# A change to a kernel

A Trainium2 kernel in raw Bass. Each change is traced through the code before it is run; then its result is given, and at the end why.

## The inputs

From the reference program:

~~~python
D_MODEL = 1024
BATCH = 1
SEQ = 256
DEPTH = 2
MEM_LEN = 256
MIX_WIDTH = D_MODEL
NSA_WIDTH = MIX_WIDTH // 2
POOL_WIDTH = MIX_WIDTH - NSA_WIDTH
HEAD_DIM = 64
N_HEADS = NSA_WIDTH // HEAD_DIM
N_KV_HEADS = 2
GROUP = N_HEADS // N_KV_HEADS
KV_WIDTH = N_KV_HEADS * HEAD_DIM
ROPE_DIM = HEAD_DIM // 4
ROPE_THETA = 500000.0
CMP_LEN = 32
CMP_STRIDE = 16
CMP_HIDDEN = 256
SEL_BLOCK = 64
SEL_TOP_N = 16
N_LOCAL_BLOCKS = 2
WINDOW = 512
Q_BLOCK = 128
N_BRANCH = 3
POOL_WINDOWS = (2, 4, 8, 16)
N_POOL_GROUPS = len(POOL_WINDOWS)
POOL_GROUP = POOL_WIDTH // N_POOL_GROUPS
IN_WIDTH = NSA_WIDTH + 6 * KV_WIDTH + N_HEADS * N_BRANCH + POOL_WIDTH
X_HEADS = 4
X_HEAD_DIM = D_MODEL // X_HEADS
D_FF = 2816
N_EXPERTS = 8
TOP_K = 2
D_FF_EXPERT = 3584
N_DENSE = (DEPTH + 1) // 2
N_MOE = DEPTH // 2
EPS = 1e-6
kernel_name = "hybrid_nsa_pool_moe_block"
~~~

The reference program's inputs, by name, type and shape:

~~~text
x: float32 [1, 256, 1024]
mem: float32 [1, 256, 1024]
norm_mix: float32 [2, 1024]
w_in: float32 [2, 1024, 1816]
cmp_pe_k: float32 [2, 32, 64]
cmp_w1_k: float32 [2, 2048, 256]
cmp_b1_k: float32 [2, 256]
cmp_w2_k: float32 [2, 256, 64]
cmp_pe_v: float32 [2, 32, 64]
cmp_w1_v: float32 [2, 2048, 256]
cmp_b1_v: float32 [2, 256]
cmp_w2_v: float32 [2, 256, 64]
w_pool: float32 [2, 4, 128, 128]
pool_scale: float32 [2, 512]
w_out: float32 [2, 1024, 1024]
norm_x: float32 [2, 1024]
norm_mem: float32 [2, 1024]
wq_x: float32 [2, 1024, 1024]
wk_x: float32 [2, 1024, 1024]
wv_x: float32 [2, 1024, 1024]
wo_x: float32 [2, 1024, 1024]
norm_ffn: float32 [2, 1024]
ffn_wg: float32 [1, 1024, 2816]
ffn_wu: float32 [1, 1024, 2816]
ffn_wd: float32 [1, 2816, 1024]
moe_router: float32 [1, 1024, 8]
moe_wg: float32 [1, 8, 1024, 3584]
moe_wu: float32 [1, 8, 1024, 3584]
moe_wd: float32 [1, 8, 3584, 1024]
norm_final: float32 [1024]
~~~

## The kernel

This version passes the check below. Parts that the changes do not touch are left out, as marked.

~~~python
from contextlib import ExitStack
import numpy as np
import concourse.bass as bass
from concourse import mybir
F32 = mybir.dt.float32
F32R = mybir.dt.float32r
BF16 = mybir.dt.bfloat16
I32 = mybir.dt.int32
ALU = mybir.AluOpType
ACT = mybir.ActivationFunctionType
AX = mybir.AxisListType.X
P = 128
DEPTH, SEQ, D = 2, 256, 1024
NT = SEQ // P
KD = D // P
HEADS, HD, GRP = 8, 64, 4
NSA_W, POOL_W, IN_W = 512, 512, 1816
# ... lines 18 to 22 left out
E, MOE_STEP, MOE_STEPS = 8, 512, 7
CAP = 96
PIECE = 32
RING = 7
HALF = 3 * P
SMALL_CAP, QUART = 64, 256
SMALL_AT = (1, 3)
LAST_STATIC, N_SMALL = 5, 4
RANK_OF_ITEM = (0, 4, 1, 5, 2, 3)
DOWN_SLOT = (0, 1, 2, 0, 1, 2, 1)
NCOL = 17
# ... lines 34 to 43 left out
SMALL_W = _o
CONST = {}
_o = 0
for _n, _w in (("band", 4 * 384), ("ident", 128), ("below", 128), ("iota", 128), ("jlt", 64), ("cos", 32), ("sin", 32),
               ("cmp_mask", 128), ("causal", 256)):
# ... lines 49 to 55 stand in the diff
PER_LAYER = (LAYER_SPLITS + FF_FILLS[0], LAYER_SPLITS + FF_FILLS[1])
MOE_FILLS = (LAYER_SPLITS + PER_LAYER[0], LAYER_SPLITS + PER_LAYER[1], FF_FILLS[2])
MOE_USED = FF_FILLS
def build(nc, x_d, mem_d, wl_d, wf_d, wm_d, small_d, const_d, router_d, gfin_d, out_d):
    ctx = ExitStack()
    with ctx:
        base = 16512
        def at(name, off, shape, dt=F32):
            return nc.alloc_sbuf_tensor_at(name, [P] + shape, dt, offset=base + off)
        def sem(name):
            return ctx.enter_context(nc.semaphore(name))
        K = 1024
# ... lines 68 to 92 left out
        C = 192 * K
        small = at("small", C, [SMALL_W])
        const = at("const", C + 3360, [CONST_KEEP])
        o = C + 3360 + 4 * CONST_KEEP
        router = at("router", o, [KD, E]); o += 256
        ident_bf = at("ident_bf", o, [P], BF16); o += 256
        causal_bf = at("causal_bf", o, [256], BF16); o += 512
# ... lines 100 to 136 stand in the diff
        keys = at("keys", 28 * K, [NT, NCOL])
        combs = at("combs", 28 * K + 256, [NT, NCOL])
        items_i = at("items_i", 28 * K + 512, [NCOL + 2], I32)
        items_f = at("items_f", 28 * K + 640, [NCOL + 2])
        gfin = at("gfin", 24 * K, [D])
        xT = at("xT", 32 * K, [KD, SEQ])
        router_g = at("router_g", 40 * K, [KD, E])
        id_tmp = at("id_tmp", 41 * K, [P])
# ... lines 145 to 148 left out
        PS = ctx.enter_context(nc.psum_tensor("PS", [P, 8, 512], F32))
        def bank(i):
            return PS[:, i, :]
        def cst(n, a=0, b=None):
            off, w = CONST[n]
            return const[:, off + a:off + (w if b is None else b)]
# ... lines 155 to 157 left out
        ident = cst("ident")
        f32 = lambda ap: ap.bitcast(F32)
        def part(row, q):
            return row.rearrange("p (h q n) -> p q h n", h=2, q=2)[:, q]
# ... lines 162 to 173 left out
        w_used = [sem(f"w_used{i}") for i in range(3)]
# ... lines 175 to 197 left out
        x_half, f_ssq, f_ms, f_rstd = sem("x_half"), sem("f_ssq"), sem("f_ms"), sem("f_rstd")
# ... lines 199 to 202 left out
        xs_half, fT_done, fn_hi, fn_lo = sem("xs_half"), sem("fT_done"), sem("fn_hi"), sem("fn_lo")
        router_ready, lg_done, rv, r_exp, pos_done, items_ready = (sem("router_ready"), sem("lg_done"), sem("rv"), sem("r_exp"),
                                                                   sem("pos_done"), sem("items_ready"))
        xT_act, xT_dve, member_ready, gt_ready = sem("xT_act"), sem("xT_dve"), sem("member_ready"), sem("gt_ready")
# ... lines 207 to 209 left out
        oh_ready, gath_done, e_ready = sem("oh_ready"), sem("gath_done"), sem("e_ready")
        mt_done, ma_done = sem("mt_done"), sem("ma_done")
        md_moved = sem("md_moved")
# ... lines 213 to 220 stand in the diff
        def unit_probs(u):
            return (probs[0][:], probs[1][:], probs[0][:, 0:1024], probs[0][:, 1024:2048])[u]
        block = ctx.enter_context(nc.Block())
        @block.sync
        def _(sp):
            xr = x_d.rearrange("(t p) d -> p t d", p=P)
            i0, i1 = CONST["ident"][0], CONST["ident"][0] + P
# ... lines 228 to 242 left out
            for l in range(DEPTH):
# ... lines 244 to 256 left out
                if l < 1:
# ... lines 258 to 285 left out
                    sp.wait_ge(w_used[2], FF_FILLS[2])
# ... lines 287 to 291 left out
            def load_up(e, p):
                sp.dma_start(ring[p % RING][:].rearrange("p k n -> p (k n)"),
                             wm_d[bass.ds(e, 1), p // 2, p % 2, :, :].rearrange("o p n -> p (o n)")).then_inc(ring_in[p % RING], 16)
            def load_item(it, e, e_before, first=False, last=False):
                for p in range(RING if first else 0, 2 * MOE_STEPS):
                    kind = (p - RING) % 2
                    if last and p in (10, 12):
                        sp.wait_ge(w_used[2], it * MOE_STEPS + (MOE_USED[2] + (p - 10) // 2 + 1))
                        load_down(e, 3 + (p - 10) // 2)
# ... lines 301 to 308 stand in the diff
                        load_down(e_before, 5)
                    if p == 4:
                        sp.wait_ge(w_used[2], it * MOE_STEPS + (MOE_USED[2] - 2))
                        load_down(e_before, 6)
                        load_down(e, 0)
                    if p == 8 and not first:
                        sp.wait_ge(w_used[2], it * MOE_STEPS + MOE_USED[2])
                        load_down(e, 1)
                        load_down(e, 2)
                    if p in (10, 12) and not last:
                        sp.wait_ge(w_used[2], it * MOE_STEPS + (MOE_USED[2] + (p - 10) // 2 + 1))
# ... lines 320 to 337 left out
            n_items = sp.value_load(items_i[0:1, NCOL:NCOL + 1], min_val=E, max_val=2 * E)
            n_large = sp.value_load(items_i[0:1, NCOL + 1:NCOL + 2], min_val=E - N_SMALL, max_val=2 * E - N_SMALL)
            n_last = n_large + (N_SMALL - 1)
# ... lines 341 to 344 left out
            last = sp.value_load(items_i[0:1, bass.ds(n_last, 1)], min_val=0, max_val=E - 1)
# ... lines 346 to 351 left out
            for i, (t, hf) in enumerate(((0, 0), (0, 1), (1, 1))):
                sp.wait_ge(first_ready, i + 1)
                sp.dma_start(part(out_d[t * P:(t + 1) * P, :], hf), part(xs[:, t, :], hf)).then_inc(out_done, 16)
            sp.wait_ge(out_done, 16 * 2 * NT)
        @block.gpsimd
        def _(pool):
            pool.dma_start(small[:, 0:32], small_d[0, :, 0:32]).then_inc(gain_in, 16)
            pool.memset(stat[:, 2:4], -0.5).then_inc(consts_ready, 1)
            pool.memset(v_bd[:], 0.0).then_inc(consts_ready, 1)
            pool.wait_ge(consts_ready, 2)
            pool.wait_ge(second_in, 16)
            pool.dma_start(small[:, 32:SMALL_W], small_d[0, :, 32:SMALL_W]).then_inc(small_in, 16)
# ... lines 364 to 366 left out
            for l in range(DEPTH):
# ... lines 368 to 376 left out
                    pool.wait_ge(f_ms, l * 4 + 2 * t + 2)
                    nc.gpsimd.tensor_tensor(stat[:, 6 + t:7 + t], stat[:, 4 + t:5 + t], stat[:, 2:3], ALU.pow).then_inc(f_rstd, 1)
                if l < DEPTH - 1:
# ... lines 380 to 418 stand in the diff
                nc.gpsimd.tensor_tensor(part(xs[:, t, :], 0), part(x[:, t, :], 0), part(gfin[:], 0), ALU.mult).then_inc(xs_half, 1)
            pool.wait_ge(f_ms, DEPTH * 4 + 2)
            nc.gpsimd.tensor_tensor(stat[:, 6:8], stat[:, 4:6], stat[:, 2:4], ALU.pow).then_inc(f_rstd, 1)
        @block.scalar
        def _(act):
            def hi(slot, loads, n=4096, raw=None):
                act.wait_ge(w_in_ring[slot], loads * 16)
                nc.scalar.activation(whi[slot][:, 0:n], (raw or stage[slot])[:, 0:n], ACT.Copy).then_inc(w_hi[slot], 1)
            def squares(src, ready=None):
                for t in range(NT):
                    if ready is not None:
                        act.wait_ge(x_ready, ready + (t + 1))
# ... lines 431 to 676 left out
            def normed(t):
                act.wait_ge(f_rstd, NT + t + 1)
                nc.scalar.activation(x_normed[:, t, :], x[:, t, :], ACT.Copy, scale=stat[:, 6 + t:7 + t]).then_inc(fn_hi, 1)
# ... lines 680 to 684 left out
            nc.scalar.activation(xT[:, :, 0:P], PS[:, 0:2, :].rearrange("p b (k t) -> p (b k) t", k=4), ACT.Copy).then_inc(xT_act, 1)
            normed(0)
            half_square(1, 1, 1)
# ... lines 688 to 696 stand in the diff
                    return
                nc.scalar.activation(down_rows[0:CAP, :, 0:HALF], PS[0:CAP, 2:4, 0:HALF], ACT.Copy, scale=gate_slot[0:CAP, :])
                nc.scalar.activation(rows_raw[CAP:P], PS[CAP:P, 2:4, 0:HALF], ACT.Copy).then_inc(md_hi, 1)
                act.wait_ge(md_hi, n_read)
                for t in range(3):
                    act.dma_start(down_rows[t * PIECE:(t + 1) * PIECE, :, HALF:512], rows_raw[CAP:P, :, t * P:(t + 1) * P]).then_inc(md_moved, 16)
            def rest_of(n_moved):
                act.wait_ge(md_moved, n_moved)
                nc.scalar.activation(down_rows[0:CAP, :, HALF:512], down_rows[0:CAP, :, HALF:512], ACT.Copy, scale=gate_slot[0:CAP, :]).then_inc(md_hi, 1)
            def last_half(steps, hf):
                act.wait_ge(w_used[0], steps + (MOE_USED[0] + hf + 1))
                nc.scalar.activation(down_last[:, hf, :], bank(2 + hf)[:, 0:QUART], ACT.Copy).then_inc(md_hi, 2 - hf)
            def last_square(hf, t):
                act.wait_ge(x_half, DEPTH * 4 + 2 * hf + t + 1)
                nc.scalar.activation(part(junk[:, t, :], hf), part(x[:, t, :], hf), ACT.Square,
                                     accum_out=stat[:, 64 + 2 * hf + t:65 + 2 * hf + t]).then_inc(f_ssq, 1)
            def turned(n, small):
# ... lines 714 to 720 stand in the diff
                    begin = first and s == 0
                    if s == 0:
                        for b in range(2):
                            act.wait_ge(gath_done, it * 2 + (b + 1))
                            for k in range(4 * b, 4 * b + 4):
                                ins = nc.scalar.activation(e_in[:, k, 0:slots], bank(6 + b)[:, (k % 4) * P:(k % 4) * P + slots], ACT.Copy,
                                                           scale=sml("g_ffn", k, k + 1))
                            ins.then_inc(e_ready, 1)
                    if begin:
                        act.wait_ge(rv, RV_DIF)
# ... lines 731 to 739 stand in the diff
                    nc.scalar.activation(hid_tok[:, 0, 0:cols], bank(0)[:, 0:cols], ACT.Silu).then_inc(f_silu, 1)
                    if s == 1 and not first and not small_before:
                        rest_of(n_moved)
            item(0, False, False, first=True)
# ... lines 744 to 763 stand in the diff
                for t in range(NT):
                    last_square(hf, t)
            act.wait_ge(xs_half, 2 * NT + 2)
            act.wait_ge(f_rstd, DEPTH * NT + 1)
            nc.scalar.activation(part(xs[:, 1, :], 0), part(xs[:, 1, :], 0), ACT.Copy, scale=stat[:, 7:8]).then_inc(fin_ready, 1)
            act.wait_ge(fin_ready, 1)
            act.dma_start(part(out_d[P:2 * P, :], 0), part(xs[:, 1, :], 0)).then_inc(out_done, 16)
        @block.tensor
        def _(pe):
            mm = nc.tensor.matmul
# ... lines 774 to 800 left out
            def scores(l, u, br, tt):
# ... lines 802 to 804 left out
                for b in range(nb):
                    hb = 512 // nk
                    rows = mask.unsqueeze(1).to_broadcast([P, hb, nk])
                    mm(bank(b0 + b).rearrange("p (h n) -> p h n", h=hb), ident_bf[:], rows, start=True, stop=False,
                       skip_group_check=True)
                for i in range(HEADS):
                    h = (i % 2) * GRP + i // 2
                    rows, c = head(h)
                    b, o_ = divmod((i // 4 * 4 + i % 2 * 2 + i % 4 // 2 if u < 2 else h) * nk, 512)
# ... lines 814 to 868 left out
            def mix_part(l, c, t, ks, done=True):
                wh, wl = weights(c % 2, ZW)
                tok = slice(t * P, (t + 1) * P)
# ... lines 872 to 907 left out
            for l in range(DEPTH):
# ... lines 909 to 1115 left out
                if l < 1:
# ... lines 1117 to 1130 left out
                    def up(kind, t, first=False):
# ... lines 1132 to 1139 left out
                        for n in range(2):
                            for k in range(KD):
                                if first and kind == 0 and n == 0 and k % 4 == 0:
                                    pe.wait_ge(fn_lo, 2 + k // 4 + 1)
                                cols = slice(n * P, (n + 1) * P)
                                ins = pair_product(bank(2 * kind + n).rearrange("p (a n) -> p a n", a=2), wh[:, k, cols], wl[:, k, cols], pairB, k)
                        ins.then_inc(w_used[slot], 1)
                    def down(t, first=False, last=False):
# ... lines 1148 to 1154 left out
                        for tt in range(NT):
                            tok = slice(tt * P, (tt + 1) * P)
                            for hf in range(2):
                                cols = slice(hf * 512, (hf + 1) * 512)
# ... lines 1159 to 1196 left out
            pe.wait_ge(x_half, 7)
# ... lines 1198 to 1201 left out
            pe.wait_ge(x_half, 8)
# ... lines 1203 to 1211 left out
            mm(bank(4)[:, 24:32], ones_bf[:], member_bf[:, 0:E], start=False, stop=True, skip_group_check=True).then_inc(pos_done, 1)
            mm(bank(5)[:, 32:40], ones_bf[:], member_bf[:, 0:E], start=True, stop=False)
            mm(bank(5)[:, 32:40], ones_bf[:], member_bf[:, E:2 * E], start=False, stop=True).then_inc(pos_done, 1)
            keep_busy(6, 11)
            def gather(it, slots):
                pe.wait_ge(oh_ready, it + 1)
                for k in range(KD):
                    out, cols = bank(6 + k // 4)[:, (k % 4) * P:(k % 4) * P + slots], slice(k * P, (k + 1) * P)
                    for t in range(NT):
# ... lines 1221 to 1230 stand in the diff
                    ins = nc.tensor.transpose(bank(4)[:, c * P:(c + 1) * P], hid_tok[:, 1, c * P:(c + 1) * P], ident)
                ins.then_inc(mt_done, 1)
            def down_half(s, hf, start, stop):
                w, cols = down_ring[DOWN_SLOT[s]], hf * 512
                for c in range(4):
                    for t in range(3):
                        a = a_T[:, c * P + t * PIECE:c * P + (t + 1) * PIECE] if c < 3 else a_T[:, t * P + CAP:(t + 1) * P]
# ... lines 1238 to 1244 left out
            def down_small(s, q, start, stop, w=None):
                w = down_ring[DOWN_SLOT[s]] if w is None else w
                for i, (c, hh) in enumerate(((0, 0), (0, 1), (1, 0), (1, 1))):
                    for h in range(2):
                        for t in range(2):
                            rows, a0 = h * SMALL_CAP + t * PIECE, c * P + hh * SMALL_CAP + t * PIECE
# ... lines 1251 to 1266 left out
            def up_e(it, s, kind, first, small):
# ... lines 1268 to 1273 left out
                if not (first and s == 0):
                    pe.wait_ge(f_mul if kind else f_silu, n + FF_STEPS)
                w = ring[r]
                for k in range(KD):
                    if kind == 0 and s == 0 and k % 4 == 0:
                        pe.wait_ge(e_ready, it * 2 + (k // 4 + 1))
                    if small:
                        for h in range(2):
                            for t in range(2):
                                rows, toks = h * SMALL_CAP + t * PIECE, slice(t * PIECE, (t + 1) * PIECE)
# ... lines 1284 to 1286 left out
                    for t in range(3):
                        rows = slice(t * PIECE, (t + 1) * PIECE)
                        mm(bank(kind)[rows, 0:3 * P], e_in[:, k, rows], w[:, k, 0:3 * P], start=(k == 0), stop=(k == KD - 1),
                           skip_group_check=True)
                    for t in range(3):
                        ins = mm(bank(kind)[CAP:P, t * P:(t + 1) * P], e_in[:, k, t * PIECE:(t + 1) * PIECE], w[:, k, 3 * P:4 * P],
                                 start=(k == 0 and t == 0), stop=(k == KD - 1), skip_group_check=True)
                ins.then_inc(w_used[kind], 1)
            def item(it, small, small_before, n_read=None, first=False, last=False, slots_next=CAP):
                for s in range(MOE_STEPS):
                    n = it * MOE_STEPS + s
# ... lines 1298 to 1325 stand in the diff
                        pe.wait_ge(ma_done, steps)
                    down_small(6, hf, False, True, down_end[1]).then_inc(w_used[0], 1)
                def last_rows(hf):
                    pe.wait_ge(md_hi, n_items * 2 + hf)
                    for tt in range(NT):
                        for h in range(2):
                            rows = slice(h * SMALL_CAP, (h + 1) * SMALL_CAP)
                            ins = mm(bank(last_bank(hf, tt) + h)[:, 0:QUART], onehot_T[rows, tt * P:(tt + 1) * P], down_last[rows, hf, :],
                                     start=True, stop=True, skip_group_check=True)
# ... lines 1335 to 1341 stand in the diff
            gather(0, CAP)
            item(0, False, False, first=True, slots_next=SMALL_CAP)
            for it in range(1, LAST_STATIC):
                item(it, it in SMALL_AT, it - 1 in SMALL_AT, it * 2 - 1, slots_next=SMALL_CAP if it + 1 in SMALL_AT else CAP)
            pe.wait_ge(items_ready, 1)
            n_items = pe.value_load(items_i[0:1, NCOL:NCOL + 1], min_val=E, max_val=2 * E)
            with pe.If(n_items == E):
# ... lines 1349 to 1355 stand in the diff
                n_end = n_large + (N_SMALL - 2)
                with pe.Fori(LAST_STATIC, n_end) as it:
# ... lines 1358 to 1364 stand in the diff
            def lo(slot, fill, n=4096, raw=None):
                dve.wait_ge(w_hi[slot], fill)
                V.tensor_tensor(wlo[slot][:, 0:n], (raw or stage[slot])[:, 0:n], f32(whi[slot][:, 0:n]), ALU.subtract).then_inc(w_lo[slot], 1)
            def lo_layer(l, s):
                lo(s % 2, l * PER_LAYER[s % 2] + (s // 2 + 1), KD * ZW if s < 4 else 4096, third if s == 2 else None)
            def both_parts(b):
                return PS[:, b:b + 2, :].rearrange("p b (a n) -> p b n a", a=2)
            def norm_scale(src, n):
                dve.wait_ge(ssq_done, n)
                V.tensor_scalar(stat[:, 4:6], stat[:, 0:2], 1.0 / D, EPS, ALU.mult, ALU.add).then_inc(ms_done, 1)
# ... lines 1375 to 1444 left out
            def mix_lo(t, h, nth):
                dve.wait_ge(m_hi, nth)
                for k in range(4 * h, 4 * h + 4):
                    tok = slice(t * P, (t + 1) * P)
# ... lines 1449 to 1472 left out
            for l in range(DEPTH):
# ... lines 1474 to 1657 left out
                if l < 1:
# ... lines 1659 to 1665 left out
                    def norm_tile(t):
                        for h in range(2):
                            dve.wait_ge(fn_hi, 2 * t + h + 1)
                            for k in range(4 * h, 4 * h + 4):
                                tok = slice(t * P, (t + 1) * P)
# ... lines 1671 to 1724 left out
                    def mix_ms(t):
                        dve.wait_ge(m_ssq, NT + 2 * t + 1)
                        V.tensor_scalar(stat[:, 68 + t:69 + t], stat[:, 64 + 2 * t:65 + 2 * t], 1.0 / D, EPS, ALU.mult, ALU.add).then_inc(m_ms, 1)
# ... lines 1728 to 1745 left out
            def step(ins):
                ins.then_inc(rv, 1)
                n_rv[0] += 1
                dve.wait_ge(rv, n_rv[0])
            cross_add(1, 0, 0)
            dve.wait_ge(router_in, 16)
# ... lines 1752 to 1762 stand in the diff
            cross_add(1, 1, 0)
            first_ms(1, 1)
# ... lines 1765 to 1791 left out
            dve.wait_ge(pos_done, 1)
# ... lines 1793 to 1795 left out
            def first_onehots():
                for t in range(NT):
                    ins = V.tensor_scalar(onehot[:, t, 0:CAP], cst("iota", 0, CAP), 1.0, keys[:, t, 0:1], ALU.add, ALU.is_equal)
                return ins
            def onehots(it, nth):
                V.scalar_tensor_tensor(out=slot_row[:], in0=slot_step[:], scalar=is_small[:, bass.ds(it, 1)], in1=slot_large[:], op0=ALU.mult, op1=ALU.add) \
# ... lines 1802 to 1820 stand in the diff
            step(V.tensor_tensor(rt[:, 208:224], rt[:, 176:192], rt[:, 0:16], ALU.mult))
            V.tensor_reduce(v1, w0, AX, ALU.add)
            step(V.tensor_reduce(v2, w1_, AX, ALU.add))
# ... lines 1824 to 1835 stand in the diff
                step(V.reciprocal(g1, gsum))
                step(V.tensor_tensor(g2, g1, ex, ALU.mult))
# ... lines 1838 to 1844 stand in the diff
            along = lambda v: v.unsqueeze(1).to_broadcast([P, E, E])
            across = lambda v: v.unsqueeze(2).to_broadcast([P, E, E])
            rank, short, ov, ov3 = rt[:, 768:776], rt[:, 776:784], rt[:, 288:296], rt[:, 640:648]
            n_over, wanted = rt[:, 320:321], rt[:, 784:784 + len(RANK_OF_ITEM)]
            def order_of_experts():
                dve.wait_ge(pos_done, 2)
# ... lines 1851 to 1866 left out
            def items_of_experts():
# ... lines 1868 to 1912 left out
                step(V.tensor_tensor(tmp7, mine, iota8.unsqueeze(1).to_broadcast([P, n_st, E]), ALU.mult))
                V.tensor_reduce(items_f[:, n_st:n_st + E], tmp, AX, ALU.add)
                V.tensor_reduce(items_f[:, 0:n_st], tmp7, AX, ALU.add)
                V.memset(is_small[:], 0.0)
                V.tensor_scalar(items_f[:, NCOL:NCOL + 1], n_all, float(E), None, ALU.add)
                step(V.tensor_scalar(items_f[:, NCOL + 1:NCOL + 2], n_all, float(E - N_SMALL), None, ALU.add))
                V.tensor_copy(items_i[:], items_f[:])
# ... lines 1920 to 1942 stand in the diff
                    if first and s == 0:
                        rest_of_routing()
# ... lines 1945 to 1990 stand in the diff
            V.tensor_scalar(stat[:, 68:70], stat[:, 64:66], 1.0 / D, EPS, ALU.mult, ALU.add).then_inc(f_ms, 1)
            dve.wait_ge(gfin_in, 16)
            def last_gain(t):
                dve.wait_ge(x_half, DEPTH * 4 + 2 + t + 1)
                V.tensor_tensor(part(xs[:, t, :], 1), part(x[:, t, :], 1), part(gfin[:], 1), ALU.mult).then_inc(x_half, 1)
# ... lines 1996 to 2003 left out
            V.tensor_scalar(part(xs[:, 0, :], 0), part(xs[:, 0, :], 0), stat[:, 6:7], None, ALU.mult).then_inc(first_ready, 1)
            dve.wait_ge(x_half, DEPTH * 4 + 6)
            V.tensor_scalar(part(xs[:, 0, :], 1), part(xs[:, 0, :], 1), stat[:, 6:7], None, ALU.mult).then_inc(first_ready, 1)
            V.tensor_scalar(part(xs[:, 1, :], 1), part(xs[:, 1, :], 1), stat[:, 7:8], None, ALU.mult).then_inc(first_ready, 1)
def layouts(inputs):
# ... lines 2009 to 2013 left out
    cols = np.concatenate([q, kv(2), kv(4), kv(0), kv(1), kv(3), kv(5), np.arange(o2, o3), np.arange(o3, IN_W)])
# ... lines 2015 to 2035 left out
    small = np.zeros((DEPTH, P, SMALL_W), f)
    def put(n, v):
        o, w = SMALL[n]
        small[:, :, o:o + w] = v.reshape(DEPTH, P, w)
# ... lines 2040 to 2051 left out
def constants():
    f = np.float32
    c = np.zeros((P, CONST_W), f)
    def put(n, v):
        o, w = CONST[n]
        c[:, o:o + w] = np.broadcast_to(v, (P, w))
# ... lines 2058 to 2069 left out
    tok = np.arange(SEQ).reshape(NT, P)
# ... lines 2071 to 2094 left out
~~~

## The check

Each version is built for the chip and then run in the instruction-level simulator with its race detector on. The run must end, and the outputs must be finite and agree with the reference within bounds. A version can fail by a data race, a semaphore race, a deadlock, NaN or inf, wrong values, a read of memory that it has not written, or a refusal by the build. The simulator fills memory that was never written with NaN and refuses most reads of bytes that still belong to an earlier tile.

## Change 1, to the kernel above

~~~diff
--- before.py
+++ after.py
@@ -49,7 +49,7 @@
     CONST[_n] = (_o, _w)
     _o += _w
 CONST_W = _o
-RV_DIF = 18
+RV_DIF = 15
 CONST_KEEP = CONST["causal"][0]
 LAYER_SPLITS = 7
 FF_FILLS = (FF_STEPS - 1, FF_STEPS, FF_STEPS + 1)
@@ -100,37 +100,28 @@
         stat = at("stat", o, [80]); o += 320
         gates = at("gates", o, [NT, 24]); o += 192
         k_cmp_T = at("k_cmp_T", o, [16]); o += 64
-        v_bd = at("v_bd", o, [2, 256]); o += 2048
+        v_bd = at("v_bd", o, [2, 256]); v_bd_at = o; o += 2048
         fold = at("fold", o, [2, 32]); o += 256
         hid = at("hid", T + 48384, [2, 2, 2 * N_CMP])
         hid_pre = z[:, 0, 0:256]
-        MOE = 32 * K
-        hid_tok = at("hid_tok", MOE, [2, 3 * P])
-        a_T = at("a_T", MOE + 4096, [3 * P])
-        down_rows, rows_raw = at("down_rows", MOE + 8192, [2, 512]), at("rows_raw", MOE + 12288, [2, HALF])
+        hid_tok = at("hid_tok", 20 * K, [2, 3 * P])
+        a_T = at("a_T", v_bd_at, [3 * P])
+        down_rows, rows_raw = at("down_rows", 8 * K, [2, 512]), at("rows_raw", 12 * K, [2, HALF])
         down_ring = [at(f"down{i}", T + i * 16 * K, [4, D]) for i in range(3)]
         down_end = [at(f"down_end{i}", o_, [4, D]) for i, o_ in enumerate((48 * K, 96 * K))]
-        down_last = at("down_last", MOE + 8192, [2, QUART])
+        down_last = at("down_last", 20 * K, [2, QUART])
         onehot, onehot_T = at("onehot", 29 * K + 512, [NT, P], F32R), at("onehot_T", 30 * K + 512, [SEQ])
         x_normed = at("x_normed", C + 1312, [NT, D])
-        slot_large, slot_step, slot_row = (at(n, 20 * K + 512 * i, [P]) for i, n in enumerate(("slot_large", "slot_step", "slot_row")))
-        is_small, tok_times, row_base, row_used = (at(n, 22 * K + 96 * i, [NCOL])
-                                                   for i, n in enumerate(("is_small", "tok_times", "row_base", "row_used")))
-        upper = at("upper", 22 * K + 512, [1])
-        sums = nc.dram_tensor("sums", (SEQ + P, D), F32, kind="Internal").ap()
-        info_tok = at("info_tok", 28 * K + 768, [NT, 4])
-        info_next = at("info_next", 28 * K + 800, [4])
-        row_f = at("row_f", 28 * K + 832, [1])
-        put_next, put_now = (at(n, 28 * K + 896 + 32 * i, [1], I32) for i, n in enumerate(("put_next", "put_now")))
-        pool_step = at("pool_step", 28 * K + 992, [1])
-        tok_id, spare, spare_neg = stat[:, 72:74], stat[:, 74:75], stat[:, 75:76]
+        slot_large, slot_step, slot_row = (at(n, o_, [P]) for n, o_ in (("slot_large", C + 160), ("slot_step", C + 672), ("slot_row", 23 * K)))
+        is_small = at("is_small", 23 * K + 512, [NCOL])
+        gate_tok = at("gate_tok", 28 * K + 768, [NT])
         gate_slot = stat[:, 62:63]
         rstd_mix = stat[:, 70:72]
         f_sil, f_act = at("f_sil", 16 * K, [512]), at("f_act", 18 * K, [512])
         f_hi, f_lo = at("f_hi", 20 * K, [2, SEQ], F32R), at("f_lo", 22 * K, [2, SEQ], F32R)
         f_hi_last, f_lo_last = at("f_hi_last", 24 * K, [2, SEQ], F32R), at("f_lo_last", 26 * K, [2, SEQ], F32R)
         e_in = at("e_in", 16 * K, [KD, P])
-        ring = [at(f"ring{i}", o_, [KD, MOE_STEP]) for i, o_ in enumerate((48 * K, 96 * K, 64 * K, 80 * K, 112 * K, 128 * K, 0))]
+        ring = [at(f"ring{i}", o_, [KD, MOE_STEP]) for i, o_ in enumerate((48 * K, 96 * K, 64 * K, 80 * K, 112 * K, 128 * K, 32 * K))]
         p_cmp = at("p_cmp", T + 18688, [16, 32])
         l_cmp = at("l_cmp", T + 47360, [16, 16])
         rt = at("rt", 24 * K, [1024])
@@ -213,8 +204,8 @@
         md_hi, ohT_done, ohT_ready, sc_done = sem("md_hi"), sem("ohT_done"), sem("ohT_ready"), sem("sc_done")
         slot_done = sem("slot_done")
         exp_table, s_half, nm_half, exps_half = sem("exp_table"), sem("s_half"), sem("nm_half"), sem("exps_half")
-        fin_ready, put_done, sums_in = sem("fin_ready"), sem("put_done"), sem("sums_in")
-        info_done, put_ready, row_done = sem("info_done"), sem("put_ready"), sem("row_done")
+        fin_ready, scat_done, scat_added = sem("fin_ready"), sem("scat_done"), sem("scat_added")
+        info_done, gate_ready = sem("info_done"), sem("gate_ready")
         first_ready = sem("first_ready")
         att_steps = [(0, 0), (0, 1), (1, 0), (1, 1), None, (2, 0), (3, 0)]
         units = [(0, 1), (1, 1), (0, 0), (1, 0)]
@@ -301,8 +292,7 @@
                     sp.wait_ge(w_used[kind], it * MOE_STEPS + ((p - RING) // 2 + 1 + MOE_USED[kind]))
                     load_up(e, p)
                     if first and p == 8:
-                        sp.wait_ge(fn_hi, 2 * NT + NT)
-                        sp.wait_ge(put_done, 32)
+                        sp.wait_ge(pos_done, 2)
                         load_up(e, 6)
                     if p == 0:
                         sp.wait_ge(w_used[2], it * MOE_STEPS + (MOE_USED[2] - 4))
@@ -380,39 +370,8 @@
                     pool.wait_ge(fn_hi, 4)
                     pool.wait_ge(fn_lo, 4)
                     pool.dma_start(small[:], small_d[l + 1]).then_inc(small_in, 16)
-            pool.wait_ge(x_half, 8)
-            for t in range(NT):
-                pool.dma_start(sums[t * P:(t + 1) * P, :], x[:, t, :]).then_inc(put_done, 16)
-            def put(it, small_before):
-                pool.drain()
-                pool.wait_ge(md_hi, it * 2)
-                pool.wait_ge(put_ready, it)
-                pool.wait_ge(put_done, it * 16 + 16)
-                nc.gpsimd.tensor_tensor(pool_step[:], stat[:, 2:3], stat[:, 3:4], ALU.mult)
-                if small_before:
-                    pool.indirect_dma_start(out=sums.rearrange("r (h n) -> (r h) n", h=2), out_offset=bass.IndirectOffsetOnAxis(ap=put_now[:], axis=0),
-                                            in_=down_rows[:, 0, :], in_offset=None, compute_op=ALU.add).then_inc(put_done, 16)
-                else:
-                    pool.indirect_dma_start(out=sums, out_offset=bass.IndirectOffsetOnAxis(ap=put_now[0:CAP, :], axis=0),
-                                            in_=down_rows[0:CAP].rearrange("p b n -> p (b n)"), in_offset=None,
-                                            compute_op=ALU.add).then_inc(put_done, 16)
             pool.wait_ge(items_ready, 1)
             pool.dma_start(gfin[:], gfin_d.partition_broadcast(P)).then_inc(gfin_in, 16)
-            n_items = pool.value_load(items_i[0:1, NCOL:NCOL + 1], min_val=E, max_val=2 * E)
-            for it in range(1, LAST_STATIC):
-                put(it, it - 1 in SMALL_AT)
-            n_large = pool.value_load(items_i[0:1, NCOL + 1:NCOL + 2], min_val=E - N_SMALL, max_val=2 * E - N_SMALL)
-            n_last = n_large + (N_SMALL - 1)
-            n_end = n_large + (N_SMALL - 2)
-            with pool.Fori(LAST_STATIC, n_end) as it:
-                put(it, False)
-            put(n_end, False)
-            put(n_last, True)
-            pool.drain()
-            pool.wait_ge(put_done, n_items * 16 + 16)
-            pool.wait_ge(w_used[1], n_items * MOE_STEPS + MOE_USED[1])
-            nc.gpsimd.tensor_tensor(pool_step[:], stat[:, 2:3], stat[:, 3:4], ALU.mult)
-            pool.dma_start(x[:], sums[0:SEQ, :].rearrange("(t p) d -> p t d", p=P)).then_inc(sums_in, 16)
             pool.wait_ge(gfin_in, 16)
             for t in range(NT):
                 pool.wait_ge(x_half, DEPTH * 4 + t + 1)
@@ -688,9 +647,10 @@
             act.wait_ge(fT_done, 7)
             nc.scalar.activation(xT[:, 0:4, P:2 * P], bank(2).rearrange("p (k t) -> p k t", k=4), ACT.Copy).then_inc(xT_act, 1)
             normed(1)
-            def rows_of(it, small_before, n_read):
-                act.wait_ge(put_ready, it)
-                act.wait_ge(put_done, it * 16 + 16)
+            def rows_of(it, small_before, n_read, n_scat):
+                act.wait_ge(gate_ready, it)
+                if n_scat is not None:
+                    act.wait_ge(scat_done, n_scat)
                 if small_before:
                     nc.scalar.activation(down_rows[:, 0, :].rearrange("p (q n) -> p q n", q=2), PS[:, 2:4, 0:QUART], ACT.Copy,
                                          scale=gate_slot).then_inc(md_hi, 2)
@@ -714,7 +674,7 @@
                 cols = QUART if small else HALF
                 act.wait_ge(mt_done, n)
                 nc.scalar.activation(a_T[:, 0:cols], bank(4)[:, 0:cols], ACT.Copy).then_inc(ma_done, 1)
-            def item(it, small, small_before, n_read=None, n_moved=None, first=False):
+            def item(it, small, small_before, n_read=None, n_moved=None, first=False, n_scat=None, last=False):
                 cols, slots = (QUART, SMALL_CAP) if small else (HALF, CAP)
                 for s in range(MOE_STEPS):
                     n = it * MOE_STEPS + s
@@ -731,9 +691,14 @@
                         nc.scalar.activation(rt[:, 260:262], rt[:, 258:260], ACT.Exp).then_inc(r_exp, 1)
                     else:
                         turned(n, small if s else small_before)
+                        if s == 5:
+                            if not last:
+                                act.wait_ge(gate_ready, it + 1)
+                            act.wait_ge(ohT_done, it + 1)
+                            nc.scalar.activation(onehot_T[:], bank(5)[:, P:P + SEQ], ACT.Copy).then_inc(ohT_ready, 1)
                         if s == 1 and not first:
                             act.wait_ge(w_used[2], it * MOE_STEPS + MOE_USED[2])
-                            rows_of(it, small_before, n_read)
+                            rows_of(it, small_before, n_read, n_scat)
                     act.wait_ge(w_used[0], n + (MOE_USED[0] + 1))
                     if not begin:
                         act.wait_ge(f_mul, n + FF_STEPS)
@@ -744,20 +709,17 @@
             act.wait_ge(items_ready, 1)
             n_items = act.value_load(items_i[0:1, NCOL:NCOL + 1], min_val=E, max_val=2 * E)
             for it in range(1, LAST_STATIC):
-                item(it, it in SMALL_AT, it - 1 in SMALL_AT, it * 2 - 1, 48 * sum(i not in SMALL_AT for i in range(it)))
+                item(it, it in SMALL_AT, it - 1 in SMALL_AT, it * 2 - 1, 48 * sum(i not in SMALL_AT for i in range(it)),
+                     n_scat=2 * (it - 1) if it > 1 else None)
             n_large = act.value_load(items_i[0:1, NCOL + 1:NCOL + 2], min_val=E - N_SMALL, max_val=2 * E - N_SMALL)
             n_last = n_large + (N_SMALL - 1)
             n_end = n_large + (N_SMALL - 2)
             with act.Fori(LAST_STATIC, n_end) as it:
-                item(it, False, False, it * 2 - 1, (it - len(SMALL_AT)) * 48)
-            item(n_end, True, False, n_large * 2 + 3, n_large * 48)
-            item(n_last, True, True, n_large * 2 + 5)
+                item(it, False, False, it * 2 - 1, (it - len(SMALL_AT)) * 48, n_scat=it * 2 - 2)
+            item(n_end, True, False, n_large * 2 + 3, n_large * 48, n_scat=n_large * 2 + 2)
+            item(n_last, True, True, n_large * 2 + 5, n_scat=n_large * 2 + 4, last=True)
             steps = n_items * MOE_STEPS
             turned(steps, True)
-            act.wait_ge(ohT_done, 1)
-            nc.scalar.activation(onehot_T[:], bank(5)[:, 0:SEQ], ACT.Copy).then_inc(ohT_ready, 1)
-            act.wait_ge(put_ready, n_items)
-            act.wait_ge(put_done, n_items * 16 + 16)
             for hf in range(2):
                 last_half(steps, hf)
             for hf in range(2):
@@ -1221,10 +1183,29 @@
                         ins = mm(out, x_normed[:, t, cols], f32(onehot[:, t, 0:slots]), start=(t == 0), stop=(t == NT - 1))
                     if k % 4 == 3:
                         ins.then_inc(gath_done, 1)
-            def info(cols):
+            def slots_turned(it, last):
+                pe.wait_ge(gt_ready, it + 1)
+                if not last:
+                    for t in range(NT):
+                        ins = mm(bank(5)[:, 0:1], f32(onehot[:, t, :]), gate_tok[:, t:t + 1], start=(t == 0), stop=(t == NT - 1))
+                    ins.then_inc(info_done, 1)
                 for t in range(NT):
-                    ins = mm(bank(5)[:, cols], f32(onehot[:, t, :]), info_tok[:, t, cols], start=(t == 0), stop=(t == NT - 1))
-                ins.then_inc(info_done, 1)
+                    ins = nc.tensor.transpose(bank(5)[:, (t + 1) * P:(t + 2) * P], f32(onehot[:, t, :]), ident)
+                ins.then_inc(ohT_done, 1)
+            def scatter(it, t, small_before, n_added):
+                if t == 0:
+                    pe.wait_ge(md_hi, it * 2)
+                    pe.wait_ge(ohT_ready, it)
+                else:
+                    pe.wait_ge(scat_added, n_added)
+                tok = slice(t * P, (t + 1) * P)
+                for h in range(2):
+                    if small_before:
+                        rows = slice(h * SMALL_CAP, (h + 1) * SMALL_CAP)
+                        ins = mm(bank(6 + h), onehot_T[rows, tok], down_rows[rows, 0, :], start=True, stop=True)
+                    else:
+                        ins = mm(bank(6 + h), onehot_T[0:CAP, tok], down_rows[0:CAP, h, :], start=True, stop=True)
+                ins.then_inc(scat_done, 1)
             def turn(n, small):
                 pe.wait_ge(f_mul, n + (FF_STEPS + 1))
                 for c in range(2 if small else 3):
@@ -1298,28 +1279,21 @@
                     begin = first and s == 0
                     for kind in range(2):
                         up_e(it, s, kind, first, small)
-                    if begin:
-                        pe.wait_ge(gt_ready, 1)
-                        info(slice(0, 3))
+                    if s in (3, 4) and not first:
+                        scatter(it, s - 3, small_before, n_read)
+                    if s == 4:
+                        slots_turned(it, last)
                     if s == MOE_STEPS - 1 and not last:
+                        if not first:
+                            pe.wait_ge(scat_added, it * 2)
                         gather(it + 1, slots_next)
                     if not begin:
                         if s == 1 and not first:
                             pe.wait_ge(md_hi, n_read)
                         down_e(it if s else it - 1, (s - 1) % MOE_STEPS, n - 1, small if s else small_before, last)
                     turn(n, small)
-                    if first and s == 1:
-                        pe.wait_ge(gt_ready, 2)
-                        info(slice(3, 4))
-                    if s == 3:
-                        pe.wait_ge(oh_ready, it + 2)
-                        info(slice(0, 4))
-            def tail(n_items):
+            def tail(n_items, n_added):
                 steps = n_items * MOE_STEPS
-                pe.wait_ge(oh_ready, n_items + 2)
-                for t in range(NT):
-                    ins = nc.tensor.transpose(bank(5)[:, t * P:(t + 1) * P], f32(onehot[:, t, :]), ident)
-                ins.then_inc(ohT_done, 1)
                 def last_down(hf):
                     if hf == 0:
                         pe.wait_ge(end_landed[1], end_count[1])
@@ -1335,7 +1309,8 @@
                         ins.then_inc(sc_done, 1)
                 last_down(0)
                 last_down(1)
-                pe.wait_ge(ohT_ready, 1)
+                pe.wait_ge(ohT_ready, n_items)
+                pe.wait_ge(scat_added, n_added)
                 for hf in range(2):
                     last_rows(hf)
             pe.wait_ge(fn_hi, NT + 2 * NT)
@@ -1349,7 +1324,7 @@
                 item(LAST_STATIC, False, False, LAST_STATIC * 2 - 1, slots_next=SMALL_CAP)
                 item(E - 2, True, False, E * 2 - 5, slots_next=SMALL_CAP)
                 item(E - 1, True, True, E * 2 - 3, last=True)
-                tail(E)
+                tail(E, 2 * E - 2)
             with pe.If(n_items > E):
                 n_large = pe.value_load(items_i[0:1, NCOL + 1:NCOL + 2], min_val=E - N_SMALL, max_val=2 * E - N_SMALL)
                 n_last = n_large + (N_SMALL - 1)
@@ -1358,7 +1333,7 @@
                     item(it, False, False, it * 2 - 1)
                 item(n_end, True, False, n_large * 2 + 3, slots_next=SMALL_CAP)
                 item(n_last, True, True, n_large * 2 + 5, last=True)
-                tail(n_items)
+                tail(n_items, n_large * 2 + 6)
         @block.vector
         def _(dve):
             V = nc.vector
@@ -1752,11 +1727,6 @@
             V.tensor_copy(below_bf[:], cst("below"))
             V.memset(ones_bf[:], 1.0)
             V.tensor_tensor(router_g[:], router[:], sml("g_ffn").unsqueeze(2).to_broadcast([P, KD, E]), ALU.mult).then_inc(router_ready, 1)
-            step(V.tensor_tensor(id_tmp[:], ident, cst("iota"), ALU.mult))
-            step(V.tensor_reduce(tok_id[:, 0:1], id_tmp[:], AX, ALU.add))
-            V.tensor_scalar(tok_id[:, 1:2], tok_id[:, 0:1], float(P), None, ALU.add)
-            V.tensor_scalar(spare, tok_id[:, 0:1], float(SEQ), None, ALU.add)
-            step(V.tensor_scalar(spare_neg, tok_id[:, 0:1], -1.0, -float(SEQ), ALU.mult, ALU.add))
             cross_add(1, 0, 1)
             first_ms(1, 0)
             second_ms(1, 0)
@@ -1802,19 +1772,14 @@
                     .then_inc(slot_done, 1)
                 dve.wait_ge(slot_done, nth)
                 for t in range(NT):
-                    V.tensor_scalar(onehot[:, t, :], slot_row[:], keys[:, t, bass.ds(it, 1)], None, ALU.is_equal)
-                V.tensor_scalar(info_tok[:, :, 2], tok_id, tok_times[:, bass.ds(it, 1)], None, ALU.mult)
-            def first_slots():
-                V.scalar_tensor_tensor(out=row_f[:], in0=info_next[:, 1:2], scalar=spare_neg, in1=info_next[:, 0:1], op0=ALU.mult, op1=ALU.add) \
-                    .then_inc(row_done, 1)
-            def slots_of(it):
-                V.scalar_tensor_tensor(out=row_f[:], in0=info_next[:, 1:2], scalar=row_used[:, bass.ds(it, 1)], in1=info_next[:, 2:3],
-                                       op0=ALU.mult, op1=ALU.add).then_inc(row_done, 1)
-            def gate_of(it, ready=None):
-                V.tensor_copy(info_tok[:, :, 3:4], combs[:, :, bass.ds(it, 1)]).then_inc(ready or gt_ready, 1)
+                    ins = V.tensor_scalar(onehot[:, t, :], slot_row[:], keys[:, t, bass.ds(it, 1)], None, ALU.is_equal)
+                ins.then_inc(oh_ready, 1)
+            def gate_of(it):
+                V.tensor_copy(gate_tok[:].unsqueeze(2), combs[:, :, bass.ds(it, 1)]).then_inc(gt_ready, 1)
+            def add_rows(n, t):
+                dve.wait_ge(scat_done, n)
+                V.tensor_tensor(x[:, t, :], x[:, t, :], PS[:, 6:8, :].rearrange("p b n -> p (b n)"), ALU.add).then_inc(scat_added, 1)
             first_onehots().then_inc(oh_ready, 1)
-            V.tensor_copy(info_tok[:, :, 0], tok_id)
-            V.memset(info_tok[:, :, 1:3], 1.0).then_inc(gt_ready, 1)
             V.tensor_scalar(rt[:, 160:176], rt[:, 144:160], 0.0, None, ALU.is_equal)
             step(V.tensor_scalar(rt[:, 176:192], rt[:, 144:160], 1.0, None, ALU.is_equal))
             V.tensor_tensor(rt[:, 192:208], rt[:, 160:176], rt[:, 0:16], ALU.mult)
@@ -1824,12 +1789,6 @@
             step(V.tensor_tensor(dif, v2, v1, ALU.subtract))
             assert n_rv[0] == RV_DIF
             def rest_of_routing():
-                dve.wait_ge(info_done, 1)
-                V.tensor_copy(info_next[:, 0:3], bank(5)[:, 0:3]).then_inc(row_done, 1)
-                dve.wait_ge(row_done, 1)
-                first_slots()
-                dve.wait_ge(row_done, 2)
-                V.tensor_scalar(put_now[:], row_f[:], spare, None, ALU.add)
                 dve.wait_ge(r_exp, 1)
                 gsum, g1, g2 = rt[:, 264:266], rt[:, 266:268], rt[:, 268:270]
                 step(V.tensor_scalar(gsum, ex, 1.0, None, ALU.add))
@@ -1838,7 +1797,6 @@
                 V.tensor_tensor(w0, m0, g1.unsqueeze(2).to_broadcast([P, NT, E]), ALU.mult)
                 step(V.tensor_tensor(w1_, m1, g2.unsqueeze(2).to_broadcast([P, NT, E]), ALU.mult))
                 step(V.tensor_tensor(combs[:, :, 0:E], w0, w1_, ALU.add))
-                gate_of(0)
             def square(c):
                 return rt[:, c:c + 64].rearrange("p (j e) -> p j e", e=E)
             iota8 = cst("iota", 0, E)
@@ -1920,23 +1878,17 @@
                 for i in SMALL_AT:
                     V.memset(is_small[:, i:i + 1], 1.0)
                 V.tensor_copy(is_small[:, n_st:n_st + E], both)
-                V.tensor_scalar(upper[:], tok_id[:, 0:1], float(SMALL_CAP) - 0.5, None, ALU.is_gt)
                 V.tensor_scalar(slot_large[:, 0:CAP], cst("iota", 0, CAP), 1.0, None, ALU.add)
                 V.memset(slot_large[:, CAP:P], -4.0 * SEQ)
                 V.memset(slot_step[:, 0:SMALL_CAP], 0.0)
                 V.memset(slot_step[:, SMALL_CAP:CAP], -float(SMALL_CAP))
-                step(V.tensor_scalar(slot_step[:, CAP:P], cst("iota", CAP, P), 4.0 * SEQ + 1 - SMALL_CAP, None, ALU.add))
-                V.tensor_scalar(tok_times[:], is_small[:], 1.0, None, ALU.add)
-                step(V.tensor_scalar(row_base[:], is_small[:], float(SEQ), None, ALU.mult))
-                step(V.tensor_scalar(row_base[:], row_base[:], spare, None, ALU.add))
-                V.scalar_tensor_tensor(out=row_used[:], in0=is_small[:], scalar=upper[:], in1=row_base[:], op0=ALU.mult, op1=ALU.subtract) \
-                    .then_inc(items_ready, 1)
+                V.tensor_scalar(slot_step[:, CAP:P], cst("iota", CAP, P), 4.0 * SEQ + 1 - SMALL_CAP, None, ALU.add).then_inc(items_ready, 1)
                 dve.wait_ge(items_ready, 1)
             def multiply(n, cols):
                 dve.wait_ge(f_silu, n + (FF_STEPS + 1))
                 dve.wait_ge(w_used[1], n + (MOE_USED[1] + 1))
                 V.tensor_tensor(hid_tok[:, 1, 0:cols], bank(1)[:, 0:cols], hid_tok[:, 0, 0:cols], ALU.mult).then_inc(f_mul, 1)
-            def item(it, small, first=False):
+            def item(it, small, n_scat=None, first=False, last=False):
                 for s in range(MOE_STEPS):
                     n = it * MOE_STEPS + s
                     multiply(n, QUART if small else HALF)
@@ -1945,46 +1897,35 @@
                         order_of_experts()
                     if first and s == 1:
                         items_of_experts()
-                    if first and s == 2:
-                        dve.wait_ge(info_done, 2)
-                        V.tensor_copy(gate_slot, bank(5)[:, 3:4]).then_inc(put_ready, 1)
-                    if s == 2:
+                    if s == 3:
                         if not first:
-                            dve.wait_ge(put_done, it * 16 + 32)
-                            V.tensor_copy(put_now[:], put_next[:])
-                            V.tensor_copy(gate_slot, info_next[:, 3:4]).then_inc(put_ready, 1)
-                        dve.wait_ge(info_done, it + 2)
-                        onehots(it + 1, it + 1)
-                        gate_of(it + 1, oh_ready)
+                            add_rows(n_scat, 0)
+                        gate_of(it)
                     if s == 4:
-                        dve.wait_ge(info_done, it + 3)
-                        V.tensor_copy(info_next[:], bank(5)[:, 0:4]).then_inc(row_done, 1)
-                        dve.wait_ge(row_done, it * 2 + 3)
-                        slots_of(it + 1)
-                        dve.wait_ge(row_done, it * 2 + 4)
-                        V.tensor_scalar(put_next[:], row_f[:], row_base[:, bass.ds(it + 1, 1)], None, ALU.add)
+                        if not first:
+                            add_rows(it * 2, 1)
+                        if not last:
+                            dve.wait_ge(info_done, it + 1)
+                            V.tensor_copy(gate_slot, bank(5)[:, 0:1]).then_inc(gate_ready, 1)
+                            dve.wait_ge(ohT_done, it + 1)
+                            onehots(it + 1, it + 1)
             item(0, False, first=True)
             for it in range(1, LAST_STATIC):
-                item(it, it in SMALL_AT)
+                item(it, it in SMALL_AT, it * 2 - 1)
             n_items = dve.value_load(items_i[0:1, NCOL:NCOL + 1], min_val=E, max_val=2 * E)
             n_large = dve.value_load(items_i[0:1, NCOL + 1:NCOL + 2], min_val=E - N_SMALL, max_val=2 * E - N_SMALL)
             n_last = n_large + (N_SMALL - 1)
             n_end = n_large + (N_SMALL - 2)
             with dve.Fori(LAST_STATIC, n_end) as it:
-                item(it, False)
-            item(n_end, True)
-            item(n_last, True)
-            dve.wait_ge(put_done, n_items * 16 + 16)
-            onehots(n_last, n_items + 1)
-            gate_of(n_last, oh_ready)
+                item(it, False, it * 2 - 1)
+            item(n_end, True, n_large * 2 + 3)
+            item(n_last, True, n_large * 2 + 5, last=True)
             def last_add(hf):
                 for t in range(NT):
                     dve.wait_ge(sc_done, 4 + (2 * hf + t + 1))
                     V.scalar_tensor_tensor(out=part(x[:, t, :], hf), in0=PS[:, last_bank(hf, t):last_bank(hf, t) + 2, 0:QUART],
-                                           scalar=info_tok[:, t, 3:4], in1=part(x[:, t, :], hf),
+                                           scalar=gate_tok[:, t:t + 1], in1=part(x[:, t, :], hf),
                                            op0=ALU.mult, op1=ALU.add).then_inc(x_half, 1)
-            dve.wait_ge(sums_in, 16)
-            dve.wait_ge(oh_ready, n_items + 2)
             for hf in range(2):
                 last_add(hf)
             dve.wait_ge(f_ssq, DEPTH * 4 + NT)
~~~

### Trace

1. Hunks in order.
- RV_DIF goes 18→15.
- Addresses: hid_tok 20K, a_T on v_bd, down_rows 8K, rows_raw 12K, down_last 20K, slot_large and slot_step in `small`, slot_row 23K, is_small after it, gate_tok new, ring6 from 0 to 32K. The DRAM `sums` is dropped.
- Semaphores: scat_done, scat_added and gate_ready replace put_done, sums_in, put_ready and row_done.
- SP: the ring6 load now waits pos_done 2.
- Pool: all puts and the reload of x are removed.
- Act: rows_of waits on gate_ready and scat_done, and onehot_T is copied at s==5.
- PE: slots_turned (bank 5) and scatter (banks 6, 7) are added, and the tail waits are changed.
- DVE: the tok_id work is removed; add_rows is added, and gate_of and onehots are rescheduled.

2. RV_DIF. The diff removes exactly three `step(` calls before `assert n_rv[0] == RV_DIF` (id_tmp, tok_id, spare_neg). 18-3=15, so the assert and Act's `wait_ge(rv, RV_DIF)` agree.

3. Address map in bytes.
- e_in is 16K..20K. hid_tok is 2·384·4=3072, so 20K..23K. slot_row is 23K..23.5K, and is_small takes 68 bytes from there. rt begins at 24K.
- a_T is 1536 of v_bd's 2048.
- down_rows is 8K..12K and rows_raw 12K..15K. Both fit in 0..16K, which the previous ring6 filled.
- gate_tok is 28K+768, beyond items_f's end at 28K+716. onehot_T ends at 31.5K and ring6 takes 32K..48K.
- slot_large and slot_step occupy C+160..C+1184, past the first 32 gain floats and before x_normed at C+1312. The offset of g_ffn inside `small` is in a left-out line.

4. Can ring6 overwrite xT or router_g while they are read? The load is issued inside p==8. That trip has already waited w_used[1] for (8-7)//2+1=1 step of item 0, after the router matmuls, gather(0) and keep_busy on PE. It then waits pos_done 2. Matmuls complete in program order by the Trainium skill's TensorE page, so PE's reads are over. The DVE temporaries of lines 145-148 are not printed.

5. scat_done and scat_added counts. Each item it≥1 adds two to each. Item 1: scatter t=0 makes scat_done 1 and DVE waits `it * 2 - 1`=1; the add makes scat_added 1; scatter t=1 waits n_read=1, giving scat_done 2 and then scat_added 2; gather(2) waits 2. Item 5: 9 and 10. n_end=n_large+2: 2·it-1=2·n_large+3, as passed. n_last: 2·n_large+5. Tail: 2·(n_large+3)=2·n_large+6. For n_items=E the last index is E-1, giving 2E-2. All agree.

6. Does Act overwrite down_rows while a scatter reads it? In item it it waits 2(it-1): item 2 waits 2, the loop `it * 2 - 2`, n_end 2·n_large+2, n_last +4. These are both scatters of the previous item. Item 1 has no predecessor. The scatter reads after `md_hi, it * 2`, and each item adds two (2 at once for small, 1+1 for large). RAW and WAR are both covered.

7. onehot generations. During item it up to s=4, onehot holds item it. PE transposes it, and ohT_done becomes it+1. DVE waits that before onehots(it+1), which makes oh_ready it+2, gather's count. Act's onehot_T copy at s==5 waits ohT_done it+1, which PE posts after both scatters of item it in order, so the old onehot_T is finished with. The next scatter waits ohT_ready ≥ it+1. The last item skips onehots but still transposes, and the tail waits ohT_ready n_items.

8. Does item 0 use unwritten onehot columns? `first_onehots` fills only 0:CAP, yet slots_turned takes all 128. The former info() also used `onehot[:, t, :]` in item 0. The new consumers after item 0 are `onehot_T[0:CAP, tok]` and `gate_slot[0:CAP, :]`. A transpose maps column j to row j, so rows 96..127 stay out of the sums. Item 1, a small item, writes the full width beforehand.

9. Small scatter: rows 0:64 go to bank 6 and 64:128 to bank 7. These are different row tiles in different banks, as the PSUM page asks. The 512 columns match down_rows[:,0,:], and large items take 96 rows with 512 columns per bank. The add reads PSUM 6:8 as its only PSUM input, legal for DVE.

10. gate values. gate_of(it) at s==3 sets gt_ready it+1; PE makes info_done it+1; DVE copies into gate_slot, gate_ready it+1. Act in item it+1 waits gate_ready it+1. Overwriting gate_slot follows info_done, which follows the scatter's md_hi wait, so Act's rest_of has finished. gate_tok's old reader is closed by the previous info_done. In n_last, gate_tok holds n_last's gate, which last_add needs.

11. Bank 5 is the suspicion. `info_done` is posted before the two transposes into bank 5 columns 128..383, while DVE reads `bank(5)[:, 0:1]` after info_done only. The bytes are disjoint, but the bank is the same. The PSUM page calls simultaneous access a collision, so no line closes this on silicon. In time, info is issued just behind up kind 1 of s=4, for it≥1 with scatter 1 between. DVE then still runs a 384-column multiply from PSUM (about half a microsecond), and for it≥1 a 1024-column add. Two 128-column transposes should end first. The earlier code had a comparable pair: gate_of(0) released PE's info(3:4) into bank 5 while order_of_experts, which waits pos_done 2, was still to run; its bank-5 read is left out. This stays open as a risk. Reuse across items is ordered: Act waits gate_ready before ohT_ready, and PE waits ohT_ready before the next info.

12. Deadlock walk for item it. PE s=3: up, scatter 0 (needs Act s=1 rest_of and the previous s=5), turn waits multiply 3. DVE s=3: multiply, add, gate_of. PE s=4: up, scatter 1 (DVE s=3), slots_turned (gt_ready), turn. DVE s=4: multiply, add, gate copy, onehots. Act s=5: `turned` needs PE's s=4 turn, then gate_ready and ohT_done. PE s=6 gather follows. No cycle appears.

13. x. Its first adds come after PE waited fn_hi NT+2NT, so Act's normed reads are done. Repeated adds are ordered by scat_added → PE → scat_done. last_add follows sc_done after scat_added n_added. Pool's writes to xs (bytes unprinted) follow x_half.

14. down_last overlays hid_tok. Act writes it after turned(steps), hence after PE's last transposes. md_hi is 2·n_items-2, then +2, then +1, matching `n_items * 2 + hf`. gfin's load at 24K waits items_ready, posted by the final DVE instruction after the in-order reads of rt.

15. Weighing. Counts, generations and overlays agree on every branch. The riskiest new access is DVE's bank 5 read beside the transposes: disjoint bytes, probably apart in time, but unordered. The gather's reuse of banks 6 and 7 after the scatter is closed by `pe.wait_ge(scat_added, it * 2)`. The forecast is a pass, with a bank race as the main alternative.

Verdict before the run: it passes the check (chance of passing: 70 in 100).

### Result

The version failed with a data race.

~~~text
PsumBankConflict: PSUM bank conflict (core 0): DVE READ(PS) and the earlier PE WRITE(PS) both use PSUM bank 5, partitions 0-31, and nothing orders them: the earlier instruction is PE instruction #3917 and engine DVE is only synchronized with PE instructions through #3915.
Prior Instruction I-5512 :  PE Matmult out=[dt.float32@PS_set+2816:[[4096, 128], [1, 128]]] in=[dt.float32@const_85_set+1536:[[2176, 128], [1, 128]], dt.float32@onehot_105_set+128:[[256, 128], [1, 128]]] start_tensor_calc=True stop_tensor_calc=True is_transpose=True tile_size=(128, 128) tile_position=(0, 0)  update:S[ohT_done]++1
Current Instruction I-16233 : DVE TensorCopy wait:S[info_done]>=1 out=[dt.float32@stat_89_set+62:[[80, 128], [1, 1]]] in=[dt.float32@PS_set+2560:[[4096, 128], [1, 1]]]  update:S[gate_ready]++1
~~~

## Trying a fix

Step 11 found this: PE #3917 is the second transpose into bank 5, posting `ohT_done`, while DVE's copy into `gate_slot` waits only `info_done`, reaching #3915. The copy needs `ohT_done` it + 1; the wait below it moves up.

~~~diff
--- before.py
+++ after.py
@@ -1907,6 +1907,6 @@
                         if not last:
                             dve.wait_ge(info_done, it + 1)
+                            dve.wait_ge(ohT_done, it + 1)
                             V.tensor_copy(gate_slot, bank(5)[:, 0:1]).then_inc(gate_ready, 1)
-                            dve.wait_ge(ohT_done, it + 1)
                             onehots(it + 1, it + 1)
             item(0, False, first=True)
~~~

Both transposes now precede DVE's bank 5 read, and Act's bank 5 read still follows it through `gate_ready`. PE posts `ohT_done` without needing anything from DVE after `gate_of`, so no cycle forms and no count changes. The remaining risk is a second fault hidden by the first, above all the new overlays over memory whose declarations are left out. A pass is likely. Chance of passing: 88 in 100.

The patched version passed the check.

The run confirms that waiting for `ohT_done` before the copy orders DVE behind both transposes; the patched version was not run on a chip. The patch cures the fault. It gives up only the overlap of the copy, and so of `gate_ready`, with the transposes. The `info_done` wait stays but is now redundant, since `ohT_done` is posted later by the same in-order engine. The printed code shows no other place to mend.

## Why change 1 failed

Two engines must be ordered by PSUM bank × quadrant, not by address, as the Trainium skill's PSUM page states. Before the change each DVE copy of an `info` result out of bank 5 waited for the last matmul of its `info` call, and PE's next bank-5 writes waited for a `gt_ready` or `oh_ready` that DVE posted after that copy. The onehot transposes into bank 5 stood only in `tail`, behind such a wait.

On a chip an actual overlap raises `PSUM_COLLISION`, and the colliding read mostly returns wrong data, here the gate that scales `down_rows`. The order is left to timing; whether they overlap in practice is not run.

The trace in hindsight. Step 11 reached the exact pair, then let a duration estimate stand in for an order ("Two 128-column transposes should end first"). The check looks for a wait that orders the accesses. The multiply's wait on `w_used[1]` covers PE's work only through the preceding up matmuls.

The "comparable pair" in the earlier code was not comparable, and step 11 was wrong that `order_of_experts` could still be to run. PE's `info(slice(3, 4))` stood after `turn(n, small)` at s == 1, which waits on `f_mul` for DVE's step-1 multiply. DVE issues that multiply after `order_of_experts()`, so any bank-5 read there was ordered before the write.

Step 15 repeated "unordered" and still forecast a pass; an unordered pair of two engines on one bank × quadrant meets the stated failure condition on every schedule. Step 12's order of events was right, but it tests only for deadlock.

The recounts of `scat_done`, `scat_added`, `md_hi`, RV_DIF and the byte map hold, and the patched version keeps those lines.

To carry over. When one PE routine posts a semaphore and then writes other columns of the same PSUM bank and quadrants, check that the reader on another engine waits for the last of those writes, or that those writes wait for the read. Disjoint columns and estimated durations do not order a bank.
